# A change to a kernel

A Trainium2 kernel in raw Bass for eight cores. Each change is traced through the code before it is run; then its result is given, and at the end why.

## The inputs

From the reference program:

~~~python
D_MODEL = 1024
BATCH = 4
SEQ = 4096
DEPTH = 1
HEAD_DIM = 64
MIX_WIDTH = D_MODEL
NSA_WIDTH = MIX_WIDTH // 2
DSA_WIDTH = MIX_WIDTH - NSA_WIDTH
NSA_HEADS = NSA_WIDTH // HEAD_DIM
NSA_KV_HEADS = 2
NSA_KV_W = NSA_KV_HEADS * HEAD_DIM
DSA_HEADS = DSA_WIDTH // HEAD_DIM
DSA_KV_HEADS = 2
DSA_KV_W = DSA_KV_HEADS * HEAD_DIM
IDX_HEADS = 4
IDX_DIM = 64
CMP_BLOCK = 32
CMP_STRIDE = 16
CMP_HIDDEN = 256
SEL_BLOCK = 64
SEL_TOPN = 16
WINDOW = 512
DSA_TOPK_MAX = 256
ROPE_THETA = 10000.0
EPS = 1e-6
Q_BLOCK = 128
SEL_Q_BLOCK = 64
NEG = -1e30
FORCE = 1e6
ATTN_SCALE = HEAD_DIM ** -0.5
IN_WIDTHS = (NSA_WIDTH, NSA_KV_W, NSA_KV_W, NSA_KV_W, NSA_KV_W, NSA_KV_W, NSA_KV_W,
             3 * NSA_HEADS, NSA_WIDTH,
             DSA_WIDTH, DSA_KV_W, DSA_KV_W, IDX_HEADS * IDX_DIM, IDX_DIM, IDX_HEADS, DSA_WIDTH)
IN_COLS = sum(IN_WIDTHS)
def setup_inputs(seed: int = 0) -> dict:
    key = jax.random.key(seed)
    k = jax.random.split(key, 18)
    L = DEPTH
    Dh = HEAD_DIM
    def nrm(kk, shape, scale):
        return jax.random.normal(kk, shape, jnp.float32) * scale
    def gain(kk, n):
        return 1.0 + 0.01 * jax.random.normal(kk, (L, n), jnp.float32)
    return {
        "x": nrm(k[0], (BATCH, SEQ, D_MODEL), 1.0),
        "norm_gain": gain(k[1], D_MODEL),
        "w_in": nrm(k[2], (L, D_MODEL, IN_COLS), D_MODEL ** -0.5),
        "nsa_q_gain": gain(k[3], Dh),
        "nsa_kc_gain": gain(k[4], Dh),
        "nsa_ks_gain": gain(k[5], Dh),
        "nsa_kw_gain": gain(k[6], Dh),
        "cmp_pe_k": nrm(k[7], (L, CMP_BLOCK, Dh), 0.1),
        "cmp_k_w1": nrm(k[8], (L, CMP_BLOCK * Dh, CMP_HIDDEN), (CMP_BLOCK * Dh) ** -0.5),
        "cmp_k_b1": nrm(k[9], (L, CMP_HIDDEN), 0.01),
        "cmp_k_w2": nrm(k[10], (L, CMP_HIDDEN, Dh), CMP_HIDDEN ** -0.5),
        "cmp_pe_v": nrm(k[11], (L, CMP_BLOCK, Dh), 0.1),
        "cmp_v_w1": nrm(k[12], (L, CMP_BLOCK * Dh, CMP_HIDDEN), (CMP_BLOCK * Dh) ** -0.5),
        "cmp_v_b1": nrm(k[13], (L, CMP_HIDDEN), 0.01),
        "cmp_v_w2": nrm(k[14], (L, CMP_HIDDEN, Dh), CMP_HIDDEN ** -0.5),
        "dsa_q_gain": gain(k[15], Dh),
        "dsa_k_gain": gain(k[16], Dh),
        "w_out": nrm(k[17], (L, MIX_WIDTH, D_MODEL), MIX_WIDTH ** -0.5),
    }
~~~

## The kernel

This version passes the check below. Parts that the changes do not touch are left out, as marked.

~~~python
import numpy as np
import ml_dtypes
from contextlib import ExitStack
import concourse.bass as bass
import concourse.mybir as mybir
from concourse.bass_utils import run_bass_kernel_spmd
F32 = mybir.dt.float32
BF16 = mybir.dt.bfloat16
U8 = mybir.dt.uint8
ALU = mybir.AluOpType
AF = mybir.ActivationFunctionType
AX = mybir.AxisListType
S_LEN = 4096
NT = 32
# ... lines 15 to 35 left out
    STEPS.extend((kind, i, kt) for kt in kts)
# ... lines 37 to 41 left out
for i_ in range(NQ):
    add_call("dsa", i_, range(2 * i_ + 2))
    add_call("sel", i_, range(2 * i_ + 2))
    if i_ + 1 < NQ:
        add_local(i_ + 1)
MIX_APART = 2
TANH_FROM = 7
FILL = {}
def put(s, *piece):
    FILL.setdefault(s, []).append(piece)
def spread(pieces, lo, hi):
    n = len(pieces)
    for k, piece in enumerate(pieces):
        put(lo + (k * (hi - lo + 1)) // n, *piece)
def front_pieces(j):
# ... lines 57 to 71 stand in the diff
    s0 = d0 + n_
    last_ = max(s0 + n_ - 3, d0 + 1)
    nxt_ = i_ + 1 < NQ
    put(d0 - 1 if i_ == 0 else d0 + max(0, min(7, n_ - 3)), "nsT", i_, 0, 1)
    at_ = d0
# ... lines 77 to 83 stand in the diff
    if nxt_:
        first_ += [("qT", i_ + 1, w, 1) for w in range(2)]
    if i_ + 2 < NQ:
        a_, b_ = front_pieces(i_ + 2)
        if i_ >= MIX_APART:
            b_.insert(4, ("mxT", i_ - 1, 0, 1))
        elif i_ >= 1:
            a_.insert(0, ("mxT", i_ - 1, 0, 1))
        second_ += a_ + b_ + [("qiT", i_ + 2, 0, 1)]
    elif i_ >= 1:
        second_.append(("mxT", i_ - 1, 0, 1))
    if i_ >= 1:
        second_ += [("out", i_ - 1, h, half) for h in range(2) for half in range(2)]
    mid_ = min(last_, at_ + 2)
    if first_:
        spread(first_, at_, mid_)
# ... lines 100 to 104 left out
def job_of(kind, j, w, half):
    return (kind, j, w, half) if kind == "idx" else (kind, j, 0) if kind == "z" else (kind, j, w)
def number_jobs():
# ... lines 108 to 113 left out
    for kind, j, w, half in order:
        key = job_of(kind, j, w, half)
        if key in JOB:
            continue
        JOB[key] = len(JOB)
        if kind in ("idx", "z"):
            BEFORE[key] = [k for k in in_bank if k]
            in_bank = [key, key]
            bank = 1
        else:
            bank = 1 - bank
            BANK[key] = bank
            BEFORE[key] = [k for k in (in_bank[bank],) if k]
            in_bank[bank] = key
number_jobs()
PAIR = {}
READ = {}
n_ = 0
for key_ in JOB:
    if key_[0] == "idx":
# ... lines 134 to 136 left out
    READ[key_] = n_
def build():
    nc = bass.Bass("TRN2", target_bir_lowering=False)
    def din(name, shape, dt=F32):
        return nc.dram_tensor(name, list(shape), dt, kind="ExternalInput").ap()
# ... lines 142 to 148 left out
    gq_d = din("gq", [128, 2, 128])
# ... lines 150 to 164 left out
    with ExitStack() as es:
        def sbuf(stack, name, shape, dt=F32):
            return stack.enter_context(nc.sbuf_tensor("s_" + name, list(shape), dt))
        def psum(name, shape, dt=F32):
            return es.enter_context(nc.psum_tensor("p_" + name, list(shape), dt))
        def sem(name):
            return es.enter_context(nc.semaphore(name))
        i4 = sbuf(es, "i4", [128, 512], BF16)
        ident = i4[:, 0:128]
        mab = sbuf(es, "mab", [128, 256], BF16)
        winneg = sbuf(es, "winneg", [128, 2, 128], BF16)
        gq = sbuf(es, "gq", [128, 2, 128])
        KT = sbuf(es, "KT", [128, 4, S_LEN], BF16)
        Vaug = sbuf(es, "Vaug", [128, NT, 3, 2, 65], BF16)
        KcT = sbuf(es, "KcT", [128, 256], BF16)
# ... lines 180 to 186 stand in the diff
        PB = [PP[0][:, 0, :], PP[0][:, 1, :], PP[1][:, 0, :], PP[1][:, 1, :], OO[:, 0, :], OO[:, 1, :]]
        FT = [FF[:, k, :].bitcast(BF16).rearrange("p (a b) -> p a b", b=128) for k in range(2)]
        T0, T1 = FT
        KcP = OO[:, 1, :].bitcast(BF16)[:, 768:1024].rearrange("p (a b) -> p a b", b=128)
        st_b = sbuf(es, "st1b", [128, 4])
        G = [sbuf(es, "G%d" % k, [128, 24]) for k in range(3)]
        wi = [sbuf(es, "wi%d" % k, [128, 4]) for k in range(2)]
        with ExitStack() as es1:
            xt_a = [sbuf(es1, "xta%d" % k, [128, 1024]) for k in range(3)]
            xn_a = [sbuf(es1, "xna%d" % k, [128, 1024], BF16) for k in range(2)]
            hT_a = [sbuf(es1, "hTa%d" % k, [128, 8, 128], BF16) for k in range(2)]
            kbuf = [sbuf(es1, "kbufa%d" % k, [128, 8, 64]) for k in range(2)]
            ktmp_a = sbuf(es1, "ktmpa", [128, 8, 64])
            ktmp2_a = sbuf(es1, "ktmp2a", [128, 8, 64])
            krot = [sbuf(es1, "krota%d" % k, [128, 8, 64], BF16) for k in range(2)]
            cs_a = [sbuf(es1, "csa%d" % k, [128, 128]) for k in range(2)]
            gk = sbuf(es1, "gk", [128, 6, 64])
            st_a = [sbuf(es1, "st1a%d" % k, [128, 4]) for k in range(2)]
            kst = [sbuf(es1, "ksta%d" % k, [128, 8]) for k in range(2)]
# ... lines 206 to 212 stand in the diff
            cbias = sbuf(es1, "cbias", [128, 4])
            b1s = sbuf(es1, "b1s", [128, 4])
            w2f = sbuf(es1, "w2f", [128, 2, 2, 64])
            w2b = sbuf(es1, "w2b", [128, 2, 2, 64], BF16)
            pef = sbuf(es1, "pef", [128, 2, 32])
            peb = sbuf(es1, "peb", [128, 2, 32], BF16)
            ovl = sbuf(es1, "ovl", [128, 2, 64], BF16)
# ... lines 220 to 226 stand in the diff
        xt = sbuf(es, "xt", [128, 1024])
        kq = [sbuf(es, "kq%d" % w, [128, 8, 64]) for w in range(2)]
        kqi = sbuf(es, "kqi", [128, 4, 64])
        QnT = [sbuf(es, "QnT%d" % k, [128, 4, 128], BF16) for k in range(2)]
        QdT = [sbuf(es, "QdT%d" % k, [128, 4, 128], BF16) for k in range(2)]
        xh = sbuf(es, "xhb", [128, 2048], BF16)
        xn_b = xh[:, 0:1024]
        hT_b = xh[:, 1024:2048].rearrange("p (a b) -> p a b", b=128)
        zt = xh[:].bitcast(F32)
        ktmp_b = sbuf(es, "ktmpb", [128, 8, 64])
        ktmp2_b = sbuf(es, "ktmp2b", [128, 8, 64])
        gcs = sbuf(es, "gcs", [128, 2, 128])
        qr = [sbuf(es, "qr%d" % w, [128, 4, 2, 64], BF16) for w in range(2)]
        qirot = sbuf(es, "qirot", [128, 4, 64], BF16)
        QiT = sbuf(es, "QiT", [128, 2, 128], BF16)
        cs_b = sbuf(es, "csb", [128, 128])
        qrs = sbuf(es, "qrs", [128, 2, 8])
        mhalf = sbuf(es, "mhalf", [128, 8])
        Zs = [sbuf(es, "Zs0", [128, 1024], BF16)]
        with ExitStack() as es3:
            kc = sbuf(es3, "kc", [128, 2, 2, 64])
            kct = sbuf(es3, "kct", [128, 2, 2, 64])
# ... lines 249 to 294 left out
        d_cs2 = sem("d_cs2")
# ... lines 296 to 347 left out
        p_F = sem("p_F")
        a_F = sem("a_F")
        v_cA = sem("v_cA")
        g_xn = sem("g_xn")
        g_qi = sem("g_qi")
        g_qr = sem("g_qr")
        v_cB = sem("v_cB")
        g_ord = sem("g_ord")
        g_A = sem("g_A")
        v_R = sem("v_R")
# ... lines 358 to 363 stand in the diff
        def stage_rows(dst, src, ncols, rows, gain=False):
            nch = (ncols + 599) // 600
            cw = (ncols + nch - 1) // nch
            for r in rows:
                for c in range(nch):
                    c0, c1 = c * cw, min((c + 1) * cw, ncols)
                    staged.append((dst(r, c0, c1), src(r, c0, c1), c1 - c0, r if gain else None))
        def w1_dst(kv):
            return lambda r, c0, c1: w1[kv][:, r * 4:(r + 1) * 4, :].rearrange("p a b -> p (a b)")[:, c0:c1]
        def w1_src(kv):
            return lambda r, c0, c1: w1_d[kv, :, r * 4:(r + 1) * 4, :].rearrange("p a b -> p (a b)")[:, c0:c1]
        stage_rows(lambda r, c0, c1: wKb[:, r, c0:c1], lambda r, c0, c1: wK_d[:, r, c0:c1], 1088, (6, 7), True)
# ... lines 376 to 384 stand in the diff
            if n < N_WK:
                e.wait_ge(v_cast, n + 1)
            elif n < N_LOOP:
                e.wait_ge(g_cast, n + 1 - N_WK)
            else:
                e.wait_ge(v_cast, N_WK + n + 1 - N_LOOP)
        def projections_done(e):
            e.wait_ge(p_mR, NT)
            e.wait_ge(v_kr, NT)
            e.wait_ge(a_kstd, NT)
            e.wait_ge(g_k2, NT)
        def compressed_done(e):
            e.wait_ge(p_cmpo, 2)
            e.wait_ge(p_kT, NT)
# ... lines 399 to 401 left out
            e.wait_ge(v_KT, NT)
            e.wait_ge(v_cb, 2)
            cast_done(e, N_ALL - 1)
            e.wait_ge(g_vc, 2)
            e.wait_ge(g_c1, 2)
        block = es.enter_context(nc.Block())
        @block.sync
        def _(e):
            def stage_in(n):
                dst, src, w, _ = staged[n]
                if n >= 3:
                    cast_done(e, n - 3)
# ... lines 414 to 435 left out
            for dst, src in ((gk[:], gk_d[:, 0:384].rearrange("p (a b) -> p a b", b=64)), (mab[:], mab_d[:, :]),
                             (winneg[:], win_d[:, :, :]), (gq[:], gq_d[:, :, :])):
# ... lines 438 to 444 left out
            for t in range(NT):
                if t + 4 < NT:
# ... lines 447 to 449 left out
                if t >= 1 and t + 1 < NT:
                    load_cs(t + 1)
                if t == 0:
                    stage_in(N_WK)
                stage_in(N_WK + 2 * t + 1)
            def load_x2(j):
                if j >= 1:
                    e.wait_ge(g_xn, j)
                    e.wait_ge(d_x2, 16 * j)
                if j > TANH_FROM:
# ... lines 460 to 466 stand in the diff
            def load_masks(i):
                if i >= 1:
                    e.wait_ge(p_sc, END["cmp", i - 1])
                    e.wait_ge(d_cmpneg, 16 * i)
                e.dma_start(out=cmpneg[:], in_=cmpneg_d[i * 128:(i + 1) * 128, :]).then_inc(d_cmpneg, 16)
                if i >= 1:
                    e.wait_ge(v_nsel, 2 * (i - 1) + 2)
                    e.wait_ge(d_tab, 16 * i)
                e.dma_start(out=tab[:], in_=tab_d[i * 128:(i + 1) * 128, :]).then_inc(d_tab, 16)
            def load_residual(i):
                if i >= 1:
                    e.wait_ge(d_y, 16 * i)
                e.dma_start(out=xr[:], in_=x_own[i * 128:(i + 1) * 128, :]).then_inc(d_res, 16)
            def store(i):
                e.wait_ge(v_out, 2 * i + 2)
                e.dma_start(out=y[i * 128:(i + 1) * 128, :], in_=xr[:]).then_inc(d_y, 16)
            e.wait_ge(a_xn1, NT)
            e.wait_ge(a_sq, NT)
            load_x2(0)
            for n in range(N_LOOP, N_LOOP + 3):
                stage_in(n)
            projections_done(e)
# ... lines 489 to 500 stand in the diff
            load_residual(0)
            load_x2(2)
            load_cs2(2)
            for i in range(NQ):
                if i >= 2:
                    store(i - 2)
                    load_residual(i - 1)
                if i < NQ - 1:
                    load_masks(i + 1)
                if i + 3 < NQ:
                    load_x2(i + 3)
                if i + 3 < NQ:
                    load_cs2(i + 3)
# ... lines 514 to 518 left out
        def _(e):
# ... lines 520 to 530 left out
            def project(t):
# ... lines 532 to 536 left out
                for c in range(8):
                    m = mm(PB[bA][:, 0:448], hT_a[k][:, c, :], wKb[:, c, 0:448], c == 0, c == 7)
# ... lines 539 to 541 left out
                for c in range(8):
                    m = mm(PB[bC][:, 0:384], hT_a[k][:, c, :], wKb[:, c, 704:1088], c == 0, c == 7)
# ... lines 544 to 546 left out
                for kv in range(2):
                    for c in range(8):
                        m = mm(PB[bR][:, kv * 128:(kv + 1) * 128], wKb[:, c, 448 + kv * 128:576 + kv * 128], hT_a[k][:, c, :],
# ... lines 550 to 560 left out
            cast_done(e, N_WK - 1)
            e.wait_ge(v_wK, 4)
            e.wait_ge(g_wK, 2)
            for t in range(NT):
                if t + 1 < NT:
                    x_transpose(t + 1)
                project(t)
                if t >= 2:
                    key_transpose(t - 2)
            def position_bias(kv):
                if kv == 0:
                    cast_done(e, N_WK + 15)
# ... lines 573 to 579 stand in the diff
                    for l in range(32):
                        m = mm(OO[:, 0, n:n + 1], w1[kv][0:64, l, hh * 128:(hh + 1) * 128], peb[0:64, kv, l:l + 1], l == 0, l == 31)
                m.then_inc(p_bias, 1)
            def hidden(kv, hh):
                if kv == 0:
                    e.wait_ge(a_kbuf, NT)
                    e.wait_ge(a_V, NT)
                    e.wait_ge(a_raw, NT)
                else:
                    e.wait_ge(a_hid, hh + 1)
                for l in range(32):
# ... lines 591 to 595 left out
            def compress_out(kv):
                e.wait_ge(a_hid, 2 * kv + 2)
                e.wait_ge(v_cb, kv + 1)
                if kv == 0:
                    e.wait_ge(a_raw, NT)
# ... lines 601 to 613 left out
            def bank_free(key):
                for before in BEFORE[key]:
                    if before[0] == "out":
                        e.wait_ge(v_out, 2 * before[1] + before[2] + 1)
                    else:
                        e.wait_ge(a_F, READ[before])
            def transpose_job(key, srcs):
                bank_free(key)
                for c, src in enumerate(srcs):
                    m = tr(FT[BANK[key]][:, c, :], src)
                m.then_inc(p_F, 1)
            def project_job(key, half, lhs, rhs, c0, n, parts):
                bank = BANK[key]
                if half == 0 or parts == 1:
                    bank_free(key)
                k0, k1 = (0, 8) if parts == 1 else (4 * half, 4 * half + 4)
# ... lines 630 to 633 left out
            def silu_job(j, w, half):
                if (w, half) == (0, 0):
                    bank_free(("z", j, 0))
                for kc in range(4 * half, 4 * half + 4):
                    m = mm(FF[:, w, :], hT_b[:, kc, :], wQb[:, kc, 1024 * w + 512:1024 * w + 1024], kc == 0, kc == 7)
                if (w, half) == (1, 1):
                    m.then_inc(p_F, 1)
            def index_job(key):
                _, j, ch, pair = key
                w = min(512, nkeys(j) - ch * 512)
                bank_free(key)
                e.wait_ge(a_F, READ["qiT", j, 0])
                for h in range(2):
                    rows = slice(64 * h, 64 * h + 64)
                    m = mm(FF[:, h, 0:w], QiT[rows, pair, :], KT[rows, 3, ch * 512:ch * 512 + w], True, True)
                m.then_inc(p_F, 1)
            def piece(kind, j, w, half):
                if kind == "xT":
                    e.wait_ge(g_xn, j + 1)
                    transpose_job((kind, j, w), [xn_b[:, c * 128:(c + 1) * 128] for c in range(8)])
                elif kind == "qi":
                    e.wait_ge(a_F, READ["xT", j, 0])
                    project_job((kind, j, w), 0, hT_b, wQb, 2048, 284, 1)
                elif kind == "q":
                    project_job((kind, j, w), half, hT_b, wQb, 1024 * w, 512, 2)
                elif kind == "z":
                    silu_job(j, w, half)
                elif kind == "qiT":
                    e.wait_ge(g_qi, j)
                    transpose_job((kind, j, w), [qirot[:].rearrange("p h d -> p (h d)")[:, c * 128:(c + 1) * 128] for c in range(2)])
                elif kind == "nsT":
                    e.wait_ge(v_nsel, 2 * j + 2)
                    transpose_job((kind, j, w), [nsel[:].rearrange("p g b -> p (g b)")])
                elif kind == "qT":
                    e.wait_ge(g_qr, 2 * j + w + 1)
                    transpose_job((kind, j, w), [qr[w][:, r, :, :].rearrange("p g d -> p (g d)") for r in range(4)])
                elif kind == "mxT":
                    e.wait_ge(g_mix, j + 1)
                    transpose_job((kind, j, w), [mixed[:, c * 128:(c + 1) * 128] for c in range(8)])
                elif kind == "out":
                    e.wait_ge(a_F, READ["mxT", j, 0])
                    project_job((kind, j, w), half, mixT, wOb, 512 * w, 512, 2)
                else:
                    index_job((kind, j, w, half))
            def qk(s):
# ... lines 679 to 682 left out
                if kind == "cmp":
                    e.wait_ge(d_cmpneg, 16 * (i + 1))
                    e.wait_ge(a_F, READ["qT", i, 0])
                    keys, Q = KcT[:, ks], QnT[i % 2]
                    masks = [[(cmpneg[:, ks], i4[:])]] * 2
                elif kind == "win":
# ... lines 689 to 693 left out
                elif kind == "dsa":
                    e.wait_ge(v_negd, i + 1)
                    e.wait_ge(a_F, READ["qT", i, 1])
                    keys, Q = KT[:, 2, ks], QdT[i % 2]
                    masks = [[(negd[:, ks], i4[:])]] * 2
                else:
                    e.wait_ge(d_e4, 16)
                    e.wait_ge(a_F, READ["nsT", i, 0])
# ... lines 702 to 734 left out
            for kind, j, w, half in OPENING:
                if kind == "bias":
                    position_bias(j)
                elif kind == "hid":
                    hidden(j, w)
                elif kind == "key":
                    key_transpose(j)
                elif kind == "cmpo":
                    compress_out(j)
                elif kind == "kct":
                    compressed_key_transpose()
# ... lines 746 to 752 stand in the diff
            e.wait_ge(d_const, N_CONST)
            qk(0)
            qk(1)
            for s in range(len(STEPS)):
                if s + 2 < len(STEPS):
                    qk(s + 2)
                pv(s)
                for p in FILL.get(s, ()):
                    piece(*p)
            for p in EPILOGUE:
                piece(*p)
        @block.scalar
        def _(e):
            def act(out, in_, func, **kw):
                return e.activation(out=out, in_=in_, func=func, **kw)
            def rms(t):
# ... lines 769 to 774 left out
                act(st_a[k][:, 1:2], st_a[k][:, 0:1], AF.Sqrt, scale=1.0 / 1024.0, bias=epsb[:, 0:1]).then_inc(a_rms, 1)
# ... lines 776 to 792 left out
            def key_std(t):
                k = t % 2
                e.wait_ge(v_kss, t + 1)
                act(kst2[k][:, 0:6], kst[k][:, 0:6], AF.Sqrt, scale=1.0 / 64.0, bias=epsb[:, 0:1]).then_inc(a_kstd, 1)
# ... lines 797 to 811 left out
            cast_done(e, N_WK - 1)
            e.wait_ge(v_wK, 4)
            e.wait_ge(g_wK, 2)
            for t in range(NT):
                if t + 1 < NT:
                    copy_hT(t + 1)
                read_keys(t)
                if t + 2 < NT:
# ... lines 820 to 823 left out
                if t + 3 < NT:
                    rms(t + 3)
            def read_hidden(kv, hh):
# ... lines 827 to 830 left out
                act(hidT[:, hh, :, 0:255], PP[hh][:, :, 0:255], AF.Silu, bias=cbias[:, kv * 2 + hh:kv * 2 + hh + 1]).then_inc(a_hid, 1)
# ... lines 832 to 837 left out
            def compressed_key_std():
                e.wait_ge(v_kcs, 1)
                act(kcst[:, 1, :], kcst[:, 0, :], AF.Ln, scale=1.0 / 64.0, bias=epsb[:, 0:1]).then_inc(a_kcs, 1)
# ... lines 841 to 845 left out
            def x_front(j):
                e.wait_ge(d_x2, 16 * (j + 1))
                if j >= 1:
                    e.wait_ge(p_F, JOB["xT", j - 1, 0] + 1)
# ... lines 850 to 852 left out
            def read_out_job(key):
                kind, j, w = key[0:3]
                e.wait_ge(p_F, JOB[key] + 1)
                if kind == "idx":
                    m, n = PAIR[key[1:]], min(512, nkeys(j) - w * 512)
# ... lines 858 to 860 left out
                    act(RR[m % 2][:, :, 0:n], FF[:, :, 0:n], AF.Relu).then_inc(a_F, 1)
                    return
                if kind == "z" and j >= TANH_FROM:
                    act(zt.rearrange("p (a b) -> p a b", b=512), FF[:], AF.Tanh, scale=0.5)
                    e.wait_ge(g_xn, j + 1)
                    act(xt[:].rearrange("p (a b) -> p a b", b=512), FF[:], AF.Copy, scale=0.5).then_inc(a_F, 1)
                    return
                if kind == "z":
                    if j >= 3:
                        e.wait_ge(g_mix, j - 2)
                    act(Zs[j % 3][:].rearrange("p (a b) -> p a b", b=512), FF[:], AF.Silu).then_inc(a_F, 1)
                    return
                T, B = FT[BANK[key]], FF[:, BANK[key], :]
                if kind == "xT":
                    act(hT_b, T, AF.Copy).then_inc(a_F, 1)
                elif kind == "qi":
                    if j >= 2:
                        e.wait_ge(g_qi, j - 1)
# ... lines 879 to 883 left out
                    act(wi[j % 2][:], B[:, 280:284], AF.Copy).then_inc(a_F, 1)
                elif kind == "q":
                    if j >= 1:
                        e.wait_ge(g_qr, 2 * (j - 1) + w + 1)
                    act(kq[w][:].rearrange("p a b -> p (a b)"), B, AF.Copy).then_inc(a_F, 1)
                elif kind == "qiT":
                    act(QiT[:], T[:, 0:2, :], AF.Copy).then_inc(a_F, 1)
                elif kind == "nsT":
                    if j >= 1:
                        e.wait_ge(p_sc, END["sel", j - 1])
                    act(nselT[:], T[:, 0:1, :].to_broadcast([128, 4, 128]), AF.Copy).then_inc(a_F, 1)
                elif kind == "qT":
                    if j >= 2:
                        e.wait_ge(p_sc, END["dsa" if w else "sel", j - 2])
                    act(QT[w][j % 2][:], T[:, 0:4, :], AF.Copy).then_inc(a_F, 1)
                elif kind == "mxT":
                    act(mixT[:], T, AF.Copy).then_inc(a_F, 1)
            def read_out_pieces(pieces):
                for kind, j, w, half in pieces:
                    if kind == "idx":
                        read_out_job((kind, j, w, half))
                    elif kind == "z":
                        if (w, half) == (1, 1):
                            read_out_job((kind, j, 0))
                    elif kind != "out" and half == 1:
                        read_out_job((kind, j, w))
            def evict(kind, i):
                e.wait_ge(p_pv, END[kind, i])
                if i >= 1:
                    if kind in ("cmp", "win"):
                        e.wait_ge(g_A, i)
                    elif i >= 2 or kind == "sel":
                        e.wait_ge(g_mix, i - (kind == "dsa"))
                act(OA[kind][i % len(OA[kind])][:], OO[:, :, 0:4 * WIDTH[kind]], AF.Copy).then_inc(a_ev, 1)
            e.wait_ge(p_xT1, NT)
            x_front(0)
            for kind, j, w, half in OPENING:
                if kind == "hid":
                    if (j, w) == (0, 0):
                        projections_done(e)
                        e.wait_ge(v_hid, 1)
                    read_hidden(j, w)
                elif kind == "cmpo":
                    e.wait_ge(p_kT, NT)
                    read_compressed(j)
                elif kind == "kcs":
                    compressed_key_std()
                elif kind == "kct":
# ... lines 932 to 938 stand in the diff
                e.wait_ge(p_sc, s + 1)
                if s >= 2:
                    e.wait_ge(p_pv, s - 1)
                act(ET[s % 2][:], PP[s % 2][:], AF.Exp, scale=0.125).then_inc(a_exp, 1)
                if s == FIRST[kind, i] and s >= 1:
                    evict(*STEPS[s - 1][0:2])
                read_out_pieces(FILL.get(s - 1, ()))
                if kind == "dsa" and s == FIRST[kind, i] + 1 and i + 2 < NQ:
                    x_front(i + 2)
            evict(*STEPS[-1][0:2])
# ... lines 949 to 951 left out
        def _(e):
            done = Count()
            def tt(out, in0, in1, op):
                return e.tensor_tensor(out=out, in0=in0, in1=in1, op=op)
# ... lines 956 to 963 left out
            def cast(n):
                dst, src, w, row = staged[n]
                e.wait_ge(d_wst[n % 3], 16 * (n // 3 + 1))
                if row is None:
                    e.tensor_copy(out=dst, in_=wst[n % 3][:, 0:w]).then_inc(v_cast, 1)
                else:
                    ts(dst, wst[n % 3][:, 0:w], ngain[:, row:row + 1], None, ALU.mult).then_inc(v_cast, 1)
# ... lines 971 to 981 left out
            def key_norm(t):
# ... lines 983 to 988 left out
                tt(kb[:, 0:6, :], kb[:, 0:6, :], kst[k][:, 0:6].unsqueeze(2).to_broadcast([128, 6, 64]), ALU.mult).then_inc(v_ord, done.tick())
# ... lines 990 to 993 left out
                tt(ktmp_a[:], kb[:], cs_a[k][:, 0:64].unsqueeze(1).to_broadcast([128, 8, 64]), ALU.mult).then_inc(v_ord, done.tick())
# ... lines 995 to 1004 left out
            for r0, stg, d_stg in ((0, stgA, d_stgA), (3, stgB, d_stgB)):
                e.wait_ge(d_stg, 16)
                for r in (0, 2):
                    ts(wKb[:, r0 + r, :], stg[:, r * 1088:(r + 1) * 1088], ngain[:, r0 + r:r0 + r + 1], None, ALU.mult).then_inc(v_wK, 1)
# ... lines 1009 to 1011 left out
            for n in range(N_WK):
                cast(n)
            rms(2)
            e.wait_ge(d_const, N_CONST)
            for t in range(NT):
# ... lines 1017 to 1020 left out
                if t + 3 < NT:
# ... lines 1022 to 1027 left out
            def compressed_keys():
                e.wait_ge(a_cmpo, 1)
                flat = kc[:].rearrange("p c g d -> p (c g) d")
                flat_t = kct[:].rearrange("p c g d -> p (c g) d")
# ... lines 1032 to 1035 left out
                tt(flat, flat, kcst[:, 2, :].unsqueeze(2).to_broadcast([128, 4, 64]), ALU.mult).then_inc(v_ord, done.tick())
                e.wait_ge(v_ord, done.n)
                tt(flat, flat, gkc[:].unsqueeze(1).to_broadcast([128, 4, 64]), ALU.mult).then_inc(v_ord, done.tick())
                e.wait_ge(v_ord, done.n)
                e.wait_ge(d_csc, 16)
                def cs(c0, c1):
                    return cs_c[:, :, c0:c1].unsqueeze(2).to_broadcast([128, 2, 2, c1 - c0])
                tt(kct[:], kc[:], cs(0, 64), ALU.mult)
                tt(kct2[:, :, :, 0:32], kc[:, :, :, 32:64], cs(64, 96), ALU.mult)
                tt(kct2[:, :, :, 32:64], kc[:, :, :, 0:32], cs(96, 128), ALU.mult).then_inc(v_ord, done.tick())
                e.wait_ge(v_ord, done.n)
                tt(kcr[:], kct[:], kct2[:], ALU.add).then_inc(v_kcr, 1)
            copy_KT(NT - 3)
            e.wait_ge(g_k2, NT)
            e.wait_ge(a_kstd, NT)
            e.memset(hidT[:, :, :, 255:256], 0.0).then_inc(v_hid, 1)
            e.wait_ge(d_c1, 80)
            copy_KT(NT - 2)
# ... lines 1054 to 1063 stand in the diff
                ts(g[:], g[:], 1.0, None, ALU.add).then_inc(v_ord, done.tick())
                e.wait_ge(v_ord, done.n)
                e.reciprocal(out=g[:], in_=g[:]).then_inc(v_G, 1)
            def gate_z(j):
                e.wait_ge(a_F, READ["z", j, 0])
                e.wait_ge(g_mix, j - 2)
                stt(Zs[j % 3][:], zt, 1.0, xt[:], ALU.add, ALU.mult).then_inc(v_z, 1)
            def index_scores(j):
                n = nkeys(j)
                for ch in range(nchunks(j)):
                    w = min(512, n - ch * 512)
                    scs = SC[:, ch * 512:ch * 512 + w]
                    for h in range(4):
                        m = PAIR[j, ch, h // 2]
                        rr = RR[m % 2][:, h % 2, 0:w]
                        e.wait_ge(a_F, READ["idx", j, ch, h // 2])
# ... lines 1080 to 1131 left out
            def select(i):
# ... lines 1133 to 1145 left out
                tt(impn, oc, sm[:, 8:16].unsqueeze(2).to_broadcast([128, 8, 64]), ALU.mult).then_inc(v_ord, done.tick())
# ... lines 1147 to 1150 left out
                tt(imp[:], imp[:], tab[:].unsqueeze(1).to_broadcast([128, 2, 64]), ALU.add).then_inc(v_ord, done.tick())
# ... lines 1152 to 1166 left out
            def local_factors(i):
                Gv = G[i % 3][:].rearrange("p (h b) -> p h b", b=3)
                e.wait_ge(a_ev, CALL["win", i] + 1)
                e.wait_ge(v_G, i + 1)
                if i >= 1:
                    e.wait_ge(g_A, i)
                tt(cfA[:, 0:8], sm[:, 8:16], Gv[:, :, 0], ALU.mult)
                e.reciprocal(out=cfA[:, 8:16], in_=OH["win"][0][:, :, 64]).then_inc(v_ord, done.tick())
                e.wait_ge(v_ord, done.n)
                tt(cfA[:, 8:16], cfA[:, 8:16], Gv[:, :, 2], ALU.mult).then_inc(v_cA, 1)
# ... lines 1177 to 1187 left out
                for nh in range(2):
                    e.wait_ge(p_F, JOB["out", i, nh] + 1)
                    xs = xr[:, nh * 512:(nh + 1) * 512]
                    tt(xs, FF[:, BANK["out", i, nh], :], xs, ALU.add).then_inc(v_out, 1)
            gates(0)
            gates(1)
            compressed_done(e)
            e.tensor_copy(out=negd[:, 0:256], in_=mab[:]).then_inc(v_negd, 1)
            for i in range(NQ):
                if i >= 2:
                    residual(i - 2)
# ... lines 1199 to 1207 stand in the diff
                        if i + 2 < NQ and it == 5:
                            gates(i + 2)
                        if TANH_FROM <= i + 2 < NQ and it == 8:
                            gate_z(i + 2)
                    mask_keys(i + 1)
            residual(NQ - 2)
            global_factors(NQ - 1)
            residual(NQ - 1)
        @block.gpsimd
        def _(e):
            e.memset(epsb[:], EPS).then_inc(g_init, 1)
            e.memset(Vaug[:, :, :, :, 64:65], 1.0).then_inc(g_init, 1)
            e.wait_ge(d_gain, 32)
            for r0, stg, d_stg in ((0, stgA, d_stgA), (3, stgB, d_stgB)):
                e.wait_ge(d_stg, 16)
                e.tensor_scalar(out=wKb[:, r0 + 1, :], in0=stg[:, 1088:2176], scalar1=ngain[:, r0 + 1:r0 + 2], scalar2=None,
# ... lines 1224 to 1229 left out
            def cast(n):
                dst, src, w, row = staged[n]
                e.wait_ge(d_wst[n % 3], 16 * (n // 3 + 1))
                if row is None:
                    e.tensor_copy(out=dst, in_=wst[n % 3][:, 0:w]).then_inc(g_cast, 1)
                else:
                    e.tensor_scalar(out=dst, in0=wst[n % 3][:, 0:w], scalar1=ngain[:, row:row + 1], scalar2=None,
                                    op0=ALU.mult).then_inc(g_cast, 1)
            def swap_halves(kb, ktmp2, cs, n):
                sA = cs[:, 64:96].unsqueeze(1).to_broadcast([128, n, 32])
                sB = cs[:, 96:128].unsqueeze(1).to_broadcast([128, n, 32])
# ... lines 1241 to 1243 left out
            for t in range(NT):
# ... lines 1245 to 1249 left out
                cast(N_WK + 2 * t)
                cast(N_WK + 2 * t + 1)
            projections_done(e)
            done = Count()
            def ordered(instruction):
                instruction.then_inc(g_ord, done.tick())
                e.wait_ge(g_ord, done.n)
            def tt(out, in0, in1, op):
                return e.tensor_tensor(out=out, in0=in0, in1=in1, op=op)
            def x_norm(j):
                e.wait_ge(a_x2, j + 1)
                e.wait_ge(d_x2, 16 * (j + 1))
                ordered(e.tensor_scalar(out=st_b[:, 1:2], in0=st_b[:, 0:1], scalar1=1.0 / 1024.0, scalar2=EPS, op0=ALU.mult, op1=ALU.add))
                ordered(tt(st_b[:, 2:3], st_b[:, 1:2], mhalf[:, 0:1], ALU.pow))
                e.tensor_scalar(out=xn_b, in0=xt[:], scalar1=st_b[:, 2:3], scalar2=None, op0=ALU.mult).then_inc(g_xn, 1)
# ... lines 1265 to 1271 stand in the diff
                    e.wait_ge(p_F, JOB["qiT", j - 1, 0] + 1)
                tt(qirot[:], ktmp_b[:, 0:4, :], ktmp2_b[:, 0:4, :], ALU.add).then_inc(g_qi, 1)
            def query_gains(j):
# ... lines 1275 to 1288 stand in the diff
                    ordered(tt(ktmp_b[:, :, 0:n], ktmp_b[:, :, 0:n], ktmp_b[:, :, n:2 * n], ALU.add))
                    n //= 2
                ordered(e.tensor_scalar(out=qrs[:, w, :], in0=ktmp_b[:, :, 0], scalar1=1.0 / 64.0, scalar2=EPS, op0=ALU.mult, op1=ALU.add))
                tt(qrs[:, w, :], qrs[:, w, :], mhalf[:], ALU.pow)
                swap_halves(kb, ktmp2_b, gcs[:, w, :], 8)
                ordered(tt(ktmp_b[:], kb[:], gcs[:, w, 0:64].unsqueeze(1).to_broadcast([128, 8, 64]), ALU.mult))
                ordered(tt(ktmp_b[:], ktmp_b[:], ktmp2_b[:], ALU.add))
                if j >= 1:
                    e.wait_ge(p_F, JOB["qT", j - 1, w] + 1)
                tt(qr[w][:].rearrange("p r g d -> p g r d"), ktmp_b[:].rearrange("p (g r) d -> p g r d", g=2),
                   qrs[:, w, :].rearrange("p (g r) -> p g r", g=2).unsqueeze(3).to_broadcast([128, 2, 4, 64]), ALU.mult).then_inc(g_qr, 1)
            def by(c):
                return c.unsqueeze(2).to_broadcast([128, 8, 64])
            def mix_local(i):
# ... lines 1303 to 1306 left out
                ordered(tt(OH["win"][0][:, :, 0:64], OH["win"][0][:, :, 0:64], by(cfA[:, 8:16]), ALU.mult))
                tt(cA[:], cA[:], OH["win"][0][:, :, 0:64], ALU.add).then_inc(g_A, 1)
            def mix_global(i):
# ... lines 1310 to 1312 left out
                e.wait_ge(a_F, READ["z", i, 0])
                if i >= TANH_FROM:
                    e.wait_ge(v_z, i + 1 - TANH_FROM)
                e.wait_ge(g_A, i + 1)
                if i >= 1:
                    e.wait_ge(p_F, JOB["mxT", i - 1, 0] + 1)
                tt(Os, Os, by(cfB[:, 0:8]), ALU.mult)
                ordered(tt(Od, Od, by(cfB[:, 8:16]), ALU.mult))
                tt(Os, Os, cA[:], ALU.add)
                ordered(tt(mixed[:, 512:1024].rearrange("p (h d) -> p h d", d=64), Od, z[:, 512:1024].rearrange("p (h d) -> p h d", d=64), ALU.mult))
                tt(mixed[:, 0:512].rearrange("p (h d) -> p h d", d=64), Os, z[:, 0:512].rearrange("p (h d) -> p h d", d=64),
                   ALU.mult).then_inc(g_mix, 1)
            ordered(e.memset(mhalf[:], -0.5))
# ... lines 1326 to 1342 stand in the diff
                    if i + 2 < NQ:
                        x_norm(i + 2)
                    e.wait_ge(v_S, 2 * (i + 1))
                if i >= 1:
                    mix_global(i - 1)
                mix_local(i)
                if i + 2 < NQ:
                    if not apart:
                        x_norm(i + 2)
                    index_query(i + 2)
                    query_gains(i + 2)
                    q_norm(i + 2, 0)
                    q_norm(i + 2, 1)
            mix_global(NQ - 1)
    return nc
def _consts(p):
# ... lines 1359 to 1388 left out
    half = 32
    inv_freq = (np.float32(10000.0) ** (-np.arange(half, dtype=np.float32) / np.float32(half))).astype(np.float32)
# ... lines 1391 to 1399 left out
def _prep_weights(inp):
# ... lines 1401 to 1416 left out
    gq = np.stack([np.asarray(inp[n], f)[0] for n in ("nsa_q_gain", "dsa_q_gain")])
    gq = np.concatenate([gq, gq[:, 32:64], gq[:, 0:32]], axis=1)
    d["gq"] = np.ascontiguousarray(np.broadcast_to(gq[None], (128, 2, 128)))
# ... lines 1420 to 1456 left out
~~~

## The check

Each version is built for the chip and then run in the instruction-level simulator with its race detector on. The run must end, and the outputs must be finite and agree with the reference within bounds. A version can fail by a data race, a semaphore race, a deadlock, NaN or inf, wrong values, a read of memory that it has not written, or a refusal by the build. The simulator fills memory that was never written with NaN and refuses most reads of bytes that still belong to an earlier tile.

## Change 1, to the kernel above

~~~diff
--- before.py
+++ after.py
@@ -57,15 +57,17 @@
     return [("xT", j, 0, 1), ("qi", j, 0, 1)], [(k, j, w, half) for k in "qz" for w in range(2) for half in range(2)]
 FRONT = [front_pieces(0), front_pieces(1)]
 QUERIES = [[p for p in b if p[0] == "q"] for _, b in FRONT]
-OPENING = [("key", NT - 2, 0, 0), ("bias", 0, 0, 0), ("key", NT - 1, 0, 0), ("hid", 0, 0, 0)]
-OPENING += FRONT[0][0] + QUERIES[0] + [("hid", 0, 1, 0), ("cmpo", 0, 0, 0)] + [p for p in FRONT[0][1] if p[0] == "z"]
-OPENING += [("bias", 1, 0, 0), ("kcs", 0, 0, 0)]
-OPENING += [("hid", 1, 0, 0), ("kct", 0, 0, 0)] + FRONT[1][0] + [("hid", 1, 1, 0), ("cmpo", 1, 0, 0)]
-OPENING += [("qT", 0, w, 1) for w in range(2)] + QUERIES[1] + [("qiT", 1, 0, 1)]
+OPENING = [("key", NT - 2, 0, 0), ("bias", 0, 0, 0), ("key", NT - 1, 0, 0), ("hid", 0, 0, 0), ("xT", 0, 0, 1)]
+OPENING += [("hid", 0, 1, 0)] + QUERIES[0][0:2] + [("cmpo", 0, 0, 0)] + QUERIES[0][2:4]
+OPENING += [p for p in FRONT[0][1] if p[0] == "z"] + [("kcs", 0, 0, 0), ("qi", 0, 0, 1), ("xT", 1, 0, 1)]
+OPENING += [("bias", 1, 0, 0), ("qi", 1, 0, 1), ("hid", 1, 0, 0), ("hid", 1, 1, 0), ("kct", 0, 0, 0), ("qT", 0, 0, 1)]
+OPENING += [("cmpo", 1, 0, 0), ("qiT", 1, 0, 1)]
 PROLOGUE = [p for p in OPENING if p[0] not in ("bias", "hid", "key", "cmpo", "kcs", "kct")]
+for piece_ in [("idx", 1, 0, 0), ("idx", 1, 0, 1)] + QUERIES[1] + [("qT", 0, 1, 1)]:
+    put(0, *piece_)
 for w_ in range(2):
     for half_ in range(2):
-        put(w_, "z", 1, w_, half_)
+        put(w_ + 1, "z", 1, w_, half_)
 EPILOGUE = [("mxT", NQ - 1, 0, 1)] + [("out", NQ - 1, h, half) for h in range(2) for half in range(2)]
 for i_ in range(NQ):
     d0, n_ = FIRST["dsa", i_], 2 * i_ + 2
@@ -77,7 +79,8 @@
     if nxt_:
         for k_ in range(2 * nchunks(i_ + 1)):
             at_ = min(d0 + k_, last_)
-            put(at_, "idx", i_ + 1, k_ // 2, k_ % 2)
+            if i_ >= 1:
+                put(at_, "idx", i_ + 1, k_ // 2, k_ % 2)
     at_ = min(max(at_, s0 - 4), last_)
     end_ = END["win", i_ + 1] - 2 if nxt_ else END["sel", i_] - 2
     first_, second_ = [], []
@@ -180,7 +183,9 @@
         VcA = sbuf(es, "VcA", [128, 2, 2, 128], BF16)
         epsb = sbuf(es, "epsb", [128, 1])
         wQb = sbuf(es, "wQb", [128, 8, 2332], BF16)
-        wOb = sbuf(es, "wOb", [128, 8, 1024], BF16)
+        wKO = sbuf(es, "wKO", [128, 8704], BF16)
+        wKb = wKO[:].rearrange("p (a b) -> p a b", b=1088)
+        wOb = wKO[:, 0:8192].rearrange("p (a b) -> p a b", b=1024)
         PP = [psum("pp%d" % k, [128, 2, 512]) for k in range(2)]
         OO = psum("oo", [128, 2, 512])
         FF = psum("ff", [128, 2, 512])
@@ -206,7 +211,7 @@
             kst2 = [sbuf(es1, "kst2a%d" % k, [128, 8]) for k in range(2)]
             rawT = sbuf(es1, "rawT", [128, 2, S_LEN], BF16)
             w1k = sbuf(es1, "w1b", [128, 32, 256], BF16)
-            wKb = sbuf(es1, "wKb", [128, 8, 1088], BF16)
+            w1v = sbuf(es1, "w1vb", [128, 32, 256], BF16)
             wst = [sbuf(es1, "wst%d" % k, [128, 600]) for k in range(3)]
             ngain = sbuf(es1, "ngain", [128, 8])
             gkc = sbuf(es1, "gkc", [128, 64])
@@ -220,7 +225,6 @@
             kcr = sbuf(es1, "kcr", [128, 2, 2, 64], BF16)
             cs_c = sbuf(es1, "csc", [128, 2, 128])
             kcst = sbuf(es1, "kcst", [128, 3, 4])
-        w1v = wKb[:].rearrange("p a b -> p (a b)")[:, 0:8192].rearrange("p (l j) -> p l j", j=256)
         w1 = [w1k, w1v]
         stgA = w1k[:].rearrange("p a b -> p (a b)").bitcast(F32)
         stgB = rawT[:].rearrange("p a b -> p (a b)").bitcast(F32)
@@ -358,6 +362,7 @@
         v_S = sem("v_S")
         g_half = sem("g_half")
         g_mix = sem("g_mix")
+        g_gcs = sem("g_gcs")
         v_z = sem("v_z")
         N_CONST = 4 * 16
         staged = []
@@ -376,9 +381,9 @@
         N_WK = len(staged)
         stage_rows(w1_dst(0), w1_src(0), 1024, range(8))
         stage_rows(lambda r, c0, c1: wQb[:, r, c0:c1], lambda r, c0, c1: wQ_d[:, r, c0:c1], 2332, range(8), True)
+        stage_rows(w1_dst(1), w1_src(1), 1024, range(8))
+        N_LOOP = len(staged)
         stage_rows(lambda r, c0, c1: wOb[:, r, c0:c1], lambda r, c0, c1: wO_d[:, r, c0:c1], 1024, range(8))
-        N_LOOP = len(staged)
-        stage_rows(w1_dst(1), w1_src(1), 1024, range(8))
         N_ALL = len(staged)
         assert N_LOOP - N_WK == 2 * NT
         def cast_done(e, n):
@@ -460,7 +465,10 @@
                     e.wait_ge(v_z, j - TANH_FROM)
                 e.dma_start(out=xt[:], in_=x_own[j * 128:(j + 1) * 128, :]).then_inc(d_x2, 16)
             def load_cs2(j):
-                if j >= 1:
+                if j == 1:
+                    e.wait_ge(g_gcs, 1)
+                    e.wait_ge(d_cs2, 16)
+                elif j >= 2:
                     e.wait_ge(g_qr, 2 * j)
                     e.wait_ge(d_cs2, 16 * j)
                 e.dma_start(out=cs_b[:], in_=cs_own_d[j * 128:(j + 1) * 128, :]).then_inc(d_cs2, 16)
@@ -489,12 +497,12 @@
             load_cs2(0)
             e.wait_ge(p_kT, NT)
             e.dma_start(out=cs_c[:], in_=cs_cmp_d.rearrange("(c p) d -> p c d", p=128)).then_inc(d_csc, 16)
+            load_x2(1)
             for n in range(N_LOOP + 3, N_LOOP + 6):
                 stage_in(n)
-            load_x2(1)
+            load_cs2(1)
             for n in range(N_LOOP + 6, N_ALL):
                 stage_in(n)
-            load_cs2(1)
             compressed_done(e)
             load_masks(0)
             e.dma_start(out=e4[:], in_=e4_d[:, :, :]).then_inc(d_e4, 16)
@@ -573,7 +581,7 @@
                     e.wait_ge(g_c1, 2)
                     e.wait_ge(a_V, NT)
                 else:
-                    cast_done(e, N_ALL - 1)
+                    cast_done(e, N_LOOP - 1)
                     e.wait_ge(a_cmpo, 1)
                 for hh in range(2):
                     n = 2 * kv + hh
@@ -746,7 +754,7 @@
                 elif kind != "kcs":
                     if (kind, j) == ("xT", 0):
                         e.wait_ge(a_hT1, NT)
-                    elif (kind, j) == ("qi", 0):
+                    elif (kind, j, w, half) == ("q", 0, 0, 0):
                         e.wait_ge(v_KT, NT)
                     piece(kind, j, w, half)
             compressed_done(e)
@@ -932,7 +940,7 @@
                     read_compressed_keys()
                 elif kind not in ("bias", "key"):
                     read_out_pieces([(kind, j, w, half)])
-                    if (kind, j, w, half) == ("q", 0, 1, 1):
+                    if (kind, j) == ("xT", 0):
                         x_front(1)
             compressed_done(e)
             for s, (kind, i, kt) in enumerate(STEPS):
@@ -1054,10 +1062,14 @@
             compression_bias(0)
             copy_KT(NT - 1)
             e.wait_ge(p_mR, NT)
-            for n in range(N_LOOP, N_ALL):
+            for n in range(N_LOOP, N_LOOP + 8):
                 cast(n)
             compressed_keys()
+            for n in range(N_LOOP + 8, N_LOOP + 11):
+                cast(n)
             compression_bias(1)
+            for n in range(N_LOOP + 11, N_ALL):
+                cast(n)
             def gates(j):
                 g = G[j % 3]
                 e.wait_ge(a_F, READ["qi", j, 0])
@@ -1199,9 +1211,12 @@
                 if i >= 1:
                     global_factors(i - 1)
                 select(i)
-                local_factors(i)
+                if i >= 1:
+                    local_factors(i)
                 if i + 1 < NQ:
                     index_scores(i + 1)
+                    if i == 0:
+                        local_factors(i)
                     bracket(i + 1)
                     for it in range(NIT):
                         search_pass(i + 1, it)
@@ -1265,7 +1280,7 @@
             def index_query(j):
                 e.wait_ge(a_F, READ["qi", j, 0])
                 e.wait_ge(d_cs2, 16 * (j + 1))
-                e.wait_ge(g_qr, 2 * j)
+                e.wait_ge(g_qr, 2 * j if j >= 2 else 1)
                 swap_halves(kqi, ktmp2_b, cs_b, 4)
                 ordered(tt(ktmp_b[:, 0:4, :], kqi[:], cs_b[:, 0:64].unsqueeze(1).to_broadcast([128, 4, 64]), ALU.mult))
                 if j >= 2:
@@ -1275,14 +1290,15 @@
                 e.wait_ge(d_cs2, 16 * (j + 1))
                 if j >= 1:
                     e.wait_ge(g_qr, 2 * j)
-                ordered(tt(gcs[:], gq[:], cs_b[:].unsqueeze(1).to_broadcast([128, 2, 128]), ALU.mult))
+                tt(gcs[:], gq[:], cs_b[:].unsqueeze(1).to_broadcast([128, 2, 128]), ALU.mult).then_inc(g_gcs, 1)
+                e.wait_ge(g_gcs, j + 1)
             def q_norm(j, w):
                 kb = kq[w]
                 e.wait_ge(a_F, READ["q", j, w])
                 if j >= 1 or w == 1:
                     e.wait_ge(g_qr, 2 * j + w)
-                if j >= 1:
-                    e.wait_ge(g_qi, j)
+                if j >= 1 or w == 1:
+                    e.wait_ge(g_qi, max(j, 1))
                 ordered(tt(ktmp_b[:], kb[:], kb[:], ALU.mult))
                 n = 32
                 while n >= 1:
@@ -1326,17 +1342,17 @@
             e.wait_ge(d_const, N_CONST)
             x_norm(0)
             query_gains(0)
+            x_norm(1)
             q_norm(0, 0)
-            x_norm(1)
+            index_query(1)
             q_norm(0, 1)
-            index_query(1)
             query_gains(1)
-            q_norm(1, 0)
-            q_norm(1, 1)
             compressed_done(e)
             for k in range(NIT + 2):
                 m = e.memset(halves[:, k:k + 1], 0.5 ** k)
             m.then_inc(g_half, 1)
+            q_norm(1, 0)
+            q_norm(1, 1)
             for i in range(NQ):
                 apart = i >= MIX_APART and i + 1 < NQ
                 if apart:
~~~

### Trace

1. Hunks in order.
- OPENING is reordered: q 0 moves ahead of qi 0, hid(1,1) ahead of kct. idx 1, q 1 and qT(0,1) go to FILL[0]; z 1 goes to FILL[1] and FILL[2].
- The idx puts for `i_ = 0` are skipped.
- wKO (17408 B a partition) holds both wKb and wOb; w1v gets its own 16384 B in es1.
- A semaphore g_gcs is added.
- The staged order becomes w1k, wQb, w1v, then N_LOOP, then wOb.
- load_cs2(1) waits on g_gcs. load_x2(1) and load_cs2(1) issue earlier.
- bias 1 waits for cast N_LOOP-1. The v_KT wait moves from qi 0 to q 0. x_front(1) follows xT 0.
- The vector casts are split around compressed_keys and compression_bias(1).
- local_factors(0) comes after index_scores(1).
- GpSimd reorders its prologue and its waits on g_qr and g_qi.

2. Staging counts. w1k has 8 rows × 2 pieces = 16, wQb 8 × 4 = 32 (2332 needs four pieces), w1v 16. That is 64 = 2·NT, so `assert N_LOOP - N_WK == 2 * NT` holds. wOb adds 16 Vector casts, all without gain, so cast_done maps them to v_cast N_WK+1..N_WK+16.

3. Space. During es1, +1024 B in es (17408 against 16384) cancels −1024 B in es1. Afterwards the kernel holds 1 KiB more. The total cannot be formed from the printed lines, and the growth is small.

4. Does writing wOb destroy wKb while it is in use? The casts follow `e.wait_ge(p_mR, NT)` on Vector. In project the raw products come after the A and C products, and the Trainium skill's TensorE page states that matmuls complete in program order. All wKb reads are therefore over. The out jobs read wOb after PE's compressed_done, which has `cast_done(e, N_ALL - 1)`. w1v is now separate bytes, cast by GpSimd; bias 1 waits for g_cast 64 before it and hid(1,·) read them.

5. Is there a cycle between staging and the opening? Sync stages pieces N_LOOP..+2, passes projections_done and p_kT NT, and issues load_x2(1) on g_xn 1. It stages +3..+5 and then waits g_gcs 1. g_gcs 1 needs only x_norm(0) and query_gains(0), which need x_front(0) and d_cs2 16; both arrive without the remaining casts. Staging goes on to +7, Vector reaches compressed_keys (a_cmpo 1) and gives v_kcs. Act reaches kcs after q 0 and z 0, which do not need Vector's compressed keys. Casts +8..+10 follow; stage_in(+10) needs cast +7. Then comes compression_bias(1), fed by PE's bias 1, which stands before hid(1,0). There is no cycle.

6. hT_b. xT 0 fills it, and q 0, z 0 and qi 0 read it before PE issues xT 1. Act's copy for xT 1 waits for p_F of that transpose, after those matmuls by PE order. q 1 and z 1 read the second contents from FILL[0..2]; xT 2 is placed later, by the second_ spread. The x transposes of the first phase guard one FF bank through a_hT1, and the key transposes the other through v_KT. As q 0 is now the second job, it takes the other bank, and the moved wait stands exactly there.

7. xn_b and st_b. x_front(1) waits p_F of xT 0, hence g_xn 1; x_norm(1) waits a_x2 2. Act reaches x_front(1) right after xT 0, and load_x2(1) needs only g_xn 1 and p_kT. Key 31 precedes xT 0 on PE, so p_kT is reachable.

8. cs_b, gcs, ktmp_b. Does load_cs2(1) overwrite a table still wanted? index_query(0) is never called; only query_gains(0) reads cs_b in round 0, and its g_gcs increment comes at completion. index_query(1) waits g_qr 1, the last read of ktmp_b by q_norm(0,0). q_norm(0,1) waits g_qr 1 and g_qi max(0,1) = 1. query_gains(1) waits g_qr 2 before rewriting gcs. For j = 2, load_cs2 waits g_qr 4, and q_norm(1,·) stands behind g_qi 1 and query_gains(1). g_gcs has a single incrementer, with values 1..NQ.

9. FILL[0]. Does dsa 0 need qT(0,1) too soon? qk(s+2) is issued before FILL[s]. If dsa 0 began at step 2, qk(2) would wait for a job issued after it. add_local is not shown. dsa 0 covers two key tiles, which suggests two window tiles beside at least one cmp tile, so d0 = 3: qk(3) issues at s = 1, after FILL[0], and Act reads FILL[0] after exp(1). nsT 0 lands at d0−1 = 2, behind the last z piece, since the z puts come first. z 1 is not split by another bank user.

10. Act in FILL[0]: q 1 waits g_qr 1 and 2. GpSimd reaches both before its compressed_done. q_norm(1,0) and q_norm(1,1) now sit after it and wait for Act's step 1 and qT(0,1). load_cs2(2) waits g_qr 4, but load_masks(0) and e4 were issued before it, so the steps run. idx 1 needs qiT 1 from the opening, and nkeys(1) = 512 makes one chunk, two pairs: both are put.

11. Vector. select(0) precedes index_scores(1), so v_nsel is not delayed and nsT 0 can go. index_scores(1) waits for idx reads that Act makes at s = 1. local_factors(0) waits for win's eviction at Act's first dsa step; that needs pv of win, not Vector's later work. It still precedes bracket.

12. hid(1,1) before kct. Formerly Act read KcP (OO bank 1) before read_hidden(1,1), so compress_out(1)'s a_hid 4 implied that read was over. Now Act reads kct after hid(1,1), so a_hid 4 no longer implies that this read is over. Do they share a bank? compress_out's output lines are left out. compress_out waits v_cb kv+1, the reading of the bias in `OO[:, 0, ...]`, and bias 1 waits a_cmpo 1. Both fit an output in OO bank 0 for each kv, but do not exclude one in bank 1, where KcP lies. A skill page calls a shared bank and quadrant of PE write and Act read a collision, so this stays open but is not shown. hidT is safe: Act reads cmpo 0 out before read_hidden(1,0).

13. Weighing. No printed line gives a certain failure; the semaphore chains close without a cycle. The riskiest new access is the wOb cast over wKb, closed by `e.wait_ge(p_mR, NT)`. What remains is the kct/cmpo 1 bank overlap (B), which rests on unseen lines, then the placement of dsa 0. A pass is forecast.

Verdict before the run: it passes the check (chance of passing: 72 in 100).

### Result

The version failed with a data race.

~~~text
RaceCondition: Single-core race (core 0)
READ(s_xhb) without proper synchronization with prior op WRITE(s_xhb) which is Activation instruction #291, but this READ is only synchronized with Activation instructions through #289.
Prior Instruction I-16116 : ACT Activation out=[dt.bfloat16@s_xhb_set+1024:[[2048, 128], [1, 1024]]] in=[dt.bfloat16@p_ff_set:[[2048, 128], [1, 1024]], 0, 1, 0] func=ActivationFunctionType.Copy  update:S[a_F]++1
Current Instruction I-2636 :  PE Matmult out=[dt.float32@p_ff_set+512:[[1024, 128], [1, 512]]] in=[dt.bfloat16@s_wQb_set:[[18656, 128], [1, 512]], dt.bfloat16@s_xhb_set+1024:[[2048, 128], [1, 128]]] start_tensor_calc=True stop_tensor_calc=False tile_size=(128, 128) tile_position=(0, 0) 
~~~

## Trying a fix

The prior instruction, I-16116, is Activation #291, the Copy from FF bank 0 into `s_xhb` from element 1024, which is `hT_b`. The reader, I-2636, is a PE matmul into FF bank 1 that pairs the first 128 columns of `hT_b` with `wQb` columns 0 to 511: the first matmul of q(0,0,0). PE is ordered only behind Activation #289. In `piece`, only `qi` waits for `a_F` to reach `READ["xT", j, 0]`; `q` stood behind a preceding `qi`, and `z` relied on a preceding `qi`. The new OPENING puts `QUERIES[0]` before qi 0, so q 0 takes the other bank and `bank_free` does not wait for that copy. A repair must make `q` wait for it. The wait belongs in the `q` branch, which keeps the new order. z 0 follows q 0 on PE, and q 1 and z 1 follow qi 1, so they are covered.

~~~diff
--- before.py
+++ after.py
@@ -664,4 +664,5 @@
                     project_job((kind, j, w), 0, hT_b, wQb, 2048, 284, 1)
                 elif kind == "q":
+                    e.wait_ge(a_F, READ["xT", j, 0])
                     project_job((kind, j, w), half, hT_b, wQb, 1024 * w, 512, 2)
                 elif kind == "z":
~~~

Act reads xT 0 directly after hid(0,0), before it needs anything from q 0, so the added wait can be met and closes no cycle. In later rounds the count has already been reached behind `qi`. No space or increment count changes. The remaining risk is a fault hidden by this one: the KcP read beside compress_out(1), whose output lines are left out, or the placement of the jobs moved into FILL[0]. Neither is shown, so a pass is likelier. Chance of passing: 77 in 100.

The patched version passed the check.

The run confirms that the missing wait was the fault; the patched version was not run on a chip. The wait supplies the one order that was absent, and its repeats behind `qi` find the count already reached, so the patch cures the fault and keeps every move of the change. The try said that `z` relied on a preceding `qi`, which is not so: `silu_job` names no wait for xT, but a `z` job takes both FF banks, so its `bank_free` waits for the last users of both. Those are xT itself or jobs whose read-out on Act comes after the copy into `hT_b`. The KcP read beside compress_out(1) raised no report, though its output lines remain unseen.

## Why change 1 failed

A matmul that reads what another engine writes needs a wait on PE that covers that write, in its own piece or in one that PE has already passed. `bank_free` orders a job behind the read-outs of earlier users of the FF bank or banks that it takes, and so, where those read-outs are Act's, behind what Act did before them, but not behind a later read-out of the other bank.

Before the change the opening ran `FRONT[0][0]`, that is xT 0 then qi 0, and then the queries, so qi's wait on PE also covered the q and z matmuls.

A chip could be harmed: the Trainium skill's page "Trainium Architecture — The Big Picture" says engines run in parallel and synchronize only through semaphores, so PE can load stale or half-written activations as its stationary operand.

The trace in hindsight. Step 6 went wrong: "xT 0 fills it, and q 0, z 0 and qi 0 read it before PE issues xT 1." It checked the write-after-read order for xT 1 and never asked which PE wait puts Act's copy before q 0. It even noted that q 0 "takes the other bank", which is why `bank_free` cannot supply that order.

Step 13 then called the wOb cast the riskiest access and stated that no printed line gives a certain failure; the unprotected read was in print.

Step 6's remark on the moved `v_KT` wait concerns bank reuse and says nothing about `hT_b`. Step 12's doubt about kct beside cmpo 1 is unchanged in the patched version, which the detector accepted; a chip was not run.

To carry over. When a change reorders jobs on one engine's queue, list for each shared input buffer the job that carries the wait for its producer, and check that every reader moved ahead of that job has its own wait or an equivalent one.
